# A change to a kernel

A Trainium2 kernel in Tile for eight cores. Each change is traced through the code before it is run; then its result is given, and at the end why.

## The inputs

From the reference program:

~~~python
D_MODEL = 1024
BATCH = 1
SEQ = 512
DEPTH = 2
GRID_W = 64
CTX_LEN = 256
N_MIXERS = 2
N_CONV_LAYERS = (DEPTH + 1) // 2
N_NA_LAYERS = DEPTH // 2
CONV_WIDTH = 31
NA_HEADS = 16
NA_HEAD_DIM = D_MODEL // NA_HEADS
NA_KH = 8
NA_KW = 16
NA_KB_W = 2 * NA_KW
NA_NCB = GRID_W // NA_KW
D_FF = ((8 * D_MODEL // 3 + 127) // 128) * 128
FFN_CONV_WIDTH = 3
N_MOD = 6
RMS_EPS = 1e-6
LN_EPS = 1e-5
NEG_INF = -1e30
kernel_name = 'hybrid_conv_natten_dit_block'
_drawn_inputs = setup_float32
def setup_float32(seed: int = 0) -> dict:
    key = jax.random.key(0)
    ks = iter(jax.random.split(key, 32))
    D, F = D_MODEL, D_FF
    def nrm(shape, s):
        return jax.random.normal(next(ks), shape, jnp.float32) * s
    def gain(shape):
        return 1.0 + nrm(shape, 0.05)
    return {
        'x': nrm((BATCH, SEQ, D), 1.0),
        'c': nrm((BATCH, D), 1.0),
        'ctx': nrm((BATCH, CTX_LEN, D), 1.0),
        'c_ctx': nrm((D,), 1.0),
        'mod_w': nrm((DEPTH, D, N_MOD * D), 0.5 * D ** -0.5),
        'mod_b': nrm((DEPTH, N_MOD * D), 0.02),
        'mix_pre_g': gain((DEPTH, D)),
        'mix_post_g': gain((DEPTH, D)),
        'ffn_pre_g': gain((DEPTH, D)),
        'ffn_post_g': gain((DEPTH, D)),
        'cv_w_pw1': nrm((N_CONV_LAYERS, D, 2 * D), D ** -0.5),
        'cv_b_pw1': nrm((N_CONV_LAYERS, 2 * D), 0.02),
        'cv_w_dw': nrm((N_CONV_LAYERS, CONV_WIDTH, D), CONV_WIDTH ** -0.5),
        'cv_b_dw': nrm((N_CONV_LAYERS, D), 0.02),
        'cv_ln_g': gain((N_CONV_LAYERS, D)),
        'cv_ln_b': nrm((N_CONV_LAYERS, D), 0.02),
        'cv_w_pw2': nrm((N_CONV_LAYERS, D, D), D ** -0.5),
        'cv_b_pw2': nrm((N_CONV_LAYERS, D), 0.02),
        'na_w_qkv': nrm((N_NA_LAYERS, D, 3 * D), D ** -0.5),
        'na_w_o': nrm((N_NA_LAYERS, D, D), D ** -0.5),
        'na_rpb': nrm((N_NA_LAYERS, NA_HEADS, 2 * NA_KH - 1, 2 * NA_KW - 1), 0.5),
        'ffn_w_up': nrm((DEPTH, D, 2 * F), D ** -0.5),
        'ffn_w_dw': nrm((DEPTH, FFN_CONV_WIDTH, F), FFN_CONV_WIDTH ** -0.5),
        'ffn_b_dw': nrm((DEPTH, F), 0.02),
        'ffn_w_down': nrm((DEPTH, F, D), F ** -0.5),
    }
def setup_float32(seed=0):
    import zlib
    import numpy as np
    out = dict(_drawn_inputs(seed))
    spreads = {}
    factors = {'mix_pre_g': 2.71,
     'mix_post_g': 2.726,
     'ffn_post_g': 2.815,
     'cv_b_pw1': 8.0,
     'cv_b_dw': 3.941,
     'cv_ln_g': 2.868,
     'cv_ln_b': 7.479,
     'cv_b_pw2': 4.441,
     'ffn_b_dw': 7.896}
    for name, (base, spread) in spreads.items():
        noise = np.random.default_rng([zlib.crc32(name.encode()), seed]).standard_normal(out[name].shape)
        drawn = base * np.exp(spread * noise) if base else spread * noise
        out[name] = jnp.asarray(drawn.astype(out[name].dtype))
    for name, factor in factors.items():
        out[name] = (out[name] * factor).astype(out[name].dtype)
    return out
def setup_inputs():
    return {k: jnp.asarray(v).astype(jnp.bfloat16) for k, v in setup_float32(0).items()}
~~~

## The kernel

This version passes the check below. Parts that the changes do not touch are left out, as marked.

~~~python
import numpy as np
import ml_dtypes
from concourse import mybir
from concourse.masks import make_identity
import concourse.bass as bass
BF = mybir.dt.bfloat16
F32 = mybir.dt.float32
A = mybir.AluOpType
AF = mybir.ActivationFunctionType
AX = mybir.AxisListType
G8 = [list(range(8))]
ALL = ("core_a", "core_b", "hbm")
KT = 8
def input_shard_spec():
    return {
        "x": (None, ALL, None),
        "ctx": (None, ALL, None),
        "cv_w_dw": (None, None, ALL),
        "cv_b_dw": (None, ALL),
        "ffn_w_dw": (None, None, ALL),
        "ffn_b_dw": (None, ALL),
        "ffn_w_down": (None, ALL, None),
        "na_rpb": (None, ALL, None, None),
    }
class St:
    def __init__(self, name, n, cond):
        self.name, self.n, self.N, self.c = name, n, 8 * n, cond
def kernel(tc, ins, outs):
    nc = tc.nc
    out = outs[0]
    ins = {k: v[:] for k, v in ins.items()}
    V, S, PE, GP, SP = nc.vector, nc.scalar, nc.tensor, nc.gpsimd, nc.sync
    lat, ctx = St("l", 64, 0), St("c", 32, 1)
# ... lines 34 to 45 left out
    with (
# ... lines 47 to 49 left out
        tc.tile_pool(name="dr", bufs=1, space=bass.MemoryType.DRAM) as drp,
        tc.sbuf_pool(name="wk", bufs=1) as wk,
        tc.manual_schedule(),
    ):
        def T(name, shape, dt=BF, tag=None):
            return sb.tile(shape, dt, name=name, tag=tag or name)
        def W(name, shape, dt=BF, tag=None, bufs=1):
            return wk.tile(shape, dt, name=name, tag=tag or name, bufs=bufs)
        def mm_ps(dt=F32):
            return pmm.tile([128, 512], dt, name="mmps", tag="mm")
        def sm_ps(dt=F32):
            return psm.tile([128, 512 if dt == F32 else 1024], dt, name="smps", tag="sm")
        identt = T("identt", [128, 128])
        make_identity(nc, identt[:])
        ident = identt[:]
        mod_w = ins["mod_w"]
        w1d = ins["cv_w_pw1"][0]
        def kp(ap):
            return ap.rearrange("(k p) c -> p k c", p=128)
        def krow(ap):
            return ap.rearrange("(k p) -> k p", p=128)
        SYNC = mybir.DependencyInfo(mybir.DependencyClass.Sync, mybir.DependencyReason.DATA)
        chain = []
        def gate(d, on):
            tc.add_manual_dep(d.ins, on.ins.name, SYNC, reason="load order")
        def load(dst, src, on=None):
            d = SP.dma_start(dst, src)
            if on is not None:
                gate(d, on)
            if len(chain) >= 3:
                gate(d, chain[-3])
            chain.append(d)
            return d
        crow = T("crow", [16, 128])
        xt = T("xt", [96, 1024])
        S.dma_start(xt[0:64], ins["x"][0])
        SP.dma_start(crow[0:8], krow(ins["c"][0]))
        SP.dma_start(crow[8:16], krow(ins["c_ctx"]))
        S.dma_start(xt[64:96], ins["ctx"][0])
        pid = SP.partition_id()
        mw0a = T("mw0a", [128, 8, 256])
        SP.dma_start(mw0a[:], kp(mod_w[0, :, bass.ds(pid * 256, 256)]))
        va = T("va", [2, 128])
        SP.dma_start(va[:], krow(ins["mod_b"][0, bass.ds(pid * 256, 256)]))
        w1 = T("w1", [128, 8, 256])
        SP.dma_start(w1[:, :, 128:256], kp(w1d[:, bass.ds(pid * 128 + 1024, 128)]))
        SP.dma_start(w1[:, :, 0:128], kp(w1d[:, bass.ds(pid * 128, 128)]))
        v2 = T("v2", [42, 128])
        SP.dma_start(v2[2:10], krow(ins["mix_pre_g"][0]))
        SP.dma_start(v2[10:41], ins["cv_w_dw"][0])
        SP.dma_start(v2[41:42], ins["cv_b_dw"])
        SP.dma_start(v2[0:2], ins["cv_b_pw1"][0].rearrange("(h q) -> h q", h=2)[:, bass.ds(pid * 128, 128)])
        ones = T("ones", [128, 128])
        V.memset(ones[:], 1.0 / 1024)
# ... lines 104 to 111 left out
        V.tensor_copy(sel[:], ident[0:8, 0:8].unsqueeze(2).to_broadcast([8, 8, 64]))
        wz = T("wz", [128, 512])
        V.memset(wz[:], 0.0)
        def warm(count, ps=None):
            ps = ps or sm_ps()
            for i in range(count):
                PE.matmul(ps[:], lhsT=wz[:, 0:128], rhs=wz[:], start=True, stop=True)
        def table(func, after, slot):
            w = after.shape[0]
            S.activation(dmy[0:w, slot:slot + 1], after, func, bias=eps_l[0:w, 0:1], scale=0.0)
        table(AF.Silu, eps_r[:, 0:1], 0)
        def bc_t(g, n):
            return g.unsqueeze(2).to_broadcast([128, 8, n])
        def bc_k(r, n):
            return r.unsqueeze(1).to_broadcast([128, 8, n])
        def mean_sq(st, sq):
            ps = sm_ps()
            for k in range(KT):
                PE.matmul(ps[:, 0:st.n], lhsT=ones[:], rhs=sq[:, k], start=(k == 0), stop=(k == KT - 1))
            return ps[:, 0:st.n]
        shared = {}
        def D(name, shape, dt=BF):
            t = T(name, shape, dt)
            shared[name] = t
            return t
        m0a = D("m0a", [128, 8, 2 * 2], F32)
        m0b = D("m0b", [128, 8, 4 * 2], F32)
        m1 = D("m1", [128, 8, 6 * 2], F32)
        for st in streams:
            st.xg = [D(f"xg{st.name}{h}", [128, 8, 4 * st.n]) for h in range(2)]
# ... lines 142 to 153 left out
        with tc.collective(replica_groups=G8, shared_outs=[t[:] for n, t in shared.items() if n[:4] not in ("ag2l", "rs1l", "fin1")], sems=len(shared)) as cc:
            sems = dict(zip(shared, cc.sems))
            def allgather(name, src):
                d = shared[name]
                inc = cc.remote_dma_broadcast_einops(d[:], src, remote_sem=sems[name], repeat="R p f -> S p R f")
                cc.wait_inc(sems[name], inc, acquire=[d[:]])
            def alltoall(name, src):
                d = shared[name]
                inc = cc.remote_dma_broadcast_einops(d[:], src, remote_sem=sems[name], rearrange="R p S f -> S p R f")
                cc.wait_inc(sems[name], inc, acquire=[d[:]])
            def kview(agt):
                per = 8 // len(agt)
                vs = [a[:].rearrange("p r (k t) -> p r k t", k=per) for a in agt]
                return [vs[k // per][:, :, k % per] for k in range(KT)]
            def kq(o, lhs, av, *qs):
                for q in qs:
                    for k in (2 * q, 2 * q + 1):
                        PE.matmul(o, lhsT=lhs(k), rhs=av[k], start=(k == 0), stop=(k == KT - 1))
            def khalf(o, lhs, av, h):
                kq(o, lhs, av, 2 * h, 2 * h + 1)
            cT_ps = sm_ps(BF)
            PE.transpose(cT_ps[:, 0:16], crow[:], ident[0:16, 0:16])
            cs = T("cs", [128, 8, 2])
            S.activation(cs[:].rearrange("p k c -> p c k"), cT_ps[:, 0:16].rearrange("p (c k) -> p c k", c=2), AF.Silu)
            xT = {}
            for st, t0, t1 in ((lat, 0, 64), (ctx, 64, 96)):
                xT_ps = sm_ps(BF)
                for k in range(KT):
                    PE.transpose(xT_ps[:, k * st.n:(k + 1) * st.n], xt[t0:t1, k * 128:(k + 1) * 128], ident[t0:t1, t0:t1])
                xT[st] = xT_ps[:, 0:8 * st.n].rearrange("p (k t) -> p k t", k=8)
            for st in streams:
# ... lines 185 to 187 left out
            for st in streams:
                st.x = T("x" + st.name, [128, 8, st.n], F32)
                V.tensor_copy(st.x[:], xT[st])
            def mods(w, ntile, mb, dst):
                ps = sm_ps()
                for j in range(ntile):
                    for k in range(KT):
                        PE.matmul(ps[:, 2 * j:2 * j + 2], lhsT=w[:, k, j * 128:(j + 1) * 128], rhs=cs[:, k],
                                  start=(k == 0), stop=(k == KT - 1))
                return lambda: mods_send(ps, ntile, mb, dst)
            def mods_send(ps, ntile, mb, dst):
                mo = T("mo" + dst, [128, ntile, 2], F32)
                V.tensor_tensor(mo[:], ps[:, 0:2 * ntile].rearrange("p (j c) -> p j c", c=2),
                                mb.unsqueeze(2).to_broadcast([128, ntile, 2]), op=A.add)
                allgather(dst, mo[:].rearrange("p j c -> p (j c)"))
            def sqrt_of(st, ss, eps):
                sd = W("lnv" + st.name, [128, st.n], F32)
                S.activation(sd[:], ss, AF.Sqrt, bias=eps[:, 0:1], scale=1.0)
                return sd
            def recip(st, sd):
                r = W("rst" + st.name, [128, st.n], F32)
                V.reciprocal(r[:], sd[:])
                return r
            sd = {lat: sqrt_of(lat, mean_sq(lat, lat.sq0), eps_r)}
            va_ps = sm_ps(BF)
            PE.transpose(va_ps[:, 0:2], va[:], ident[0:2, 0:2])
            vaT = T("vaT", [128, 2], F32)
            V.tensor_copy(vaT[:], va_ps[:, 0:2])
            send_m0a = mods(mw0a, 2, vaT[:], "m0a")
            def own_r(st):
                st.r0 = W("rsf" + st.name, [128, st.n], F32)
                V.reciprocal(st.r0[:], sd[st][:])
            def own(st):
                st.xn = T("xn" + st.name, [128, 8, st.n], tag="xn" + st.name)
                for h in range(2):
                    kk = slice(4 * h, 4 * h + 4)
                    st.sent = V.tensor_tensor(st.xn[:, kk], st.x[:, kk], st.r0[:].unsqueeze(1).to_broadcast([128, 4, st.n]), op=A.mult)
                    allgather(f"xg{st.name}{h}", st.xn[:, kk].rearrange("p k t -> p (k t)"))
            sd[ctx] = sqrt_of(ctx, mean_sq(ctx, ctx.sq0), eps_r)
# ... lines 227 to 231 left out
            table(AF.Sigmoid, sd[ctx][:, 0:1], 2)
            warm(5)
            v2T_ps = sm_ps(BF)
            PE.transpose(v2T_ps[:, 0:42], v2[:], ident[0:42, 0:42])
            v2T = T("v2T", [128, 42], F32)
            V.tensor_copy(v2T[:], v2T_ps[:, 0:42])
            warm(3)
            late = ctx.sent
            mw0b = T("mw0b", [128, 8, 512], tag="mw")
            for h in range(4):
                load(mw0b[:, 2 * h:2 * h + 2], kp(mod_w[0, 256 * h:256 * h + 256, bass.ds(pid * 512 + 2048, 512)]), late)
            v1 = T("v1", [90, 128])
            for i, nm in enumerate(["mix_pre_g", "mix_post_g", "ffn_pre_g", "ffn_post_g"]):
                SP.dma_start(v1[16 * i:16 * i + 16], ins[nm].rearrange("l (k p) -> (l k) p", p=128))
            for i, nm in enumerate(["cv_ln_g", "cv_ln_b"]):
                SP.dma_start(v1[64 + 8 * i:72 + 8 * i], krow(ins[nm][0]))
            SP.dma_start(v1[80:84], krow(ins["mod_b"][0, bass.ds(pid * 512 + 2048, 512)]))
            SP.dma_start(v1[84:90], krow(ins["mod_b"][1, bass.ds(pid * 768, 768)]))
            bpw2 = T("bpw2", [8, 128])
            SP.dma_start(bpw2[:], krow(ins["cv_b_pw2"][0]))
            wp2 = T("wp2", [128, 8, 1024], tag="wbig")
            for h in range(8):
                load(wp2[:, h], ins["cv_w_pw2"][0, 128 * h:128 * h + 128])
            v3 = T("v3", [8, 352])
            for l in range(2):
                SP.dma_start(v3[4 * l:4 * l + 3], ins["ffn_w_dw"][l])
                SP.dma_start(v3[4 * l + 3:4 * l + 4], ins["ffn_b_dw"][l:l + 1])
            def vec(i, l):
                return v1T[:, 16 * i + 8 * l:16 * i + 8 * l + 8]
            def mcol(m, i, c):
                return m[:].rearrange("p r (j c) -> p (r j) c", c=2)[:, 8 * i:8 * i + 8, c]
            sh1 = T("sh1", [128, 8, 2])
            V.tensor_copy(sh1[:], m0a[:].rearrange("p r (j c) -> p (r j) c", c=2)[:, 0:8])
            b1 = T("b1", [128, 2, 2], F32)
            b1_ps = sm_ps()
            for h in range(2):
                for k in range(KT):
                    PE.matmul(b1_ps[:, 2 * h:2 * h + 2], lhsT=w1[:, k, h * 128:(h + 1) * 128], rhs=sh1[:, k],
                              start=(k == 0), stop=(k == KT - 1))
            warm(2)
            for st in streams:
                st.g1 = T("g1" + st.name, [128, 8], F32)
                V.scalar_tensor_tensor(st.g1[:], mcol(m0a, 1, st.c), 1.0, v2T[:, 2:10], op0=A.add, op1=A.mult)
                st.w1 = T("w1" + st.name, [128, 8, 256])
            for k in range(KT):
                V.tensor_scalar(lat.w1[:, k], w1[:, k], lat.g1[:, k:k + 1], None, op0=A.mult)
            V.tensor_tensor(b1[:], b1_ps[:, 0:4].rearrange("p (h c) -> p h c", c=2),
                            v2T[:, 0:2].unsqueeze(2).to_broadcast([128, 2, 2]), op=A.add)
            for k in range(KT):
                V.tensor_scalar(ctx.w1[:, k], w1[:, k], ctx.g1[:, k:k + 1], None, op0=A.mult)
            NV = 7
# ... lines 283 to 287 left out
                    S.activation(dg[:, t], ident, AF.Copy, scale=v2T[:, 10 + t:11 + t])
            for st in streams:
                st.sxxe = T("sxxe" + st.name, [128, st.n], F32)
                GP.tensor_tensor(st.sxxe[:], sd[st][:], sd[st][:], op=A.mult)
            for st in streams:
                st.pa, st.pg = mm_ps(), mm_ps()
                st.av = kview(st.xg)
            def pw1(st, q):
                for h, p in ((1, st.pg), (0, st.pa)):
                    khalf(p[:, 0:st.N], lambda k: st.w1[:, k, h * 128:(h + 1) * 128], st.av, q)
            def glu1(st):
                N = st.N
                sg = W("sg" + st.name, [128, N], BF)
                S.activation(sg[:], st.pg[:, 0:N], AF.Sigmoid, bias=b1[:, 1, st.c:st.c + 1], scale=1.0)
                st.u = T("u" + st.name, [128, N + 30])
                V.memset(st.u[:, 0:15], 0.0)
                V.memset(st.u[:, N + 15:N + 30], 0.0)
                V.scalar_tensor_tensor(st.u[:, 15:15 + N], st.pa[:, 0:N], b1[:, 0, st.c:st.c + 1], sg[:], op0=A.add, op1=A.mult)
                return sg
            pw1(lat, 0)
            pw1(lat, 1)
            glu1(lat)
            for t in range(0, NV, 2):
                S.activation(dg[:, t], ident, AF.Copy, scale=v2T[:, 10 + t:11 + t])
            pw1(ctx, 0)
            def conv_mm(st, ts, t_first, t_last):
                for t in ts:
                    PE.matmul(st.pc[:, 0:st.N], lhsT=dg[:, t], rhs=st.u[:, t:t + st.N], start=(t == t_first), stop=(t == t_last))
            lat.pc, ctx.pc = mm_ps(), mm_ps()
            conv_mm(lat, range(NV, 31), NV, 30)
            pw1(ctx, 1)
            acc = W("cacc", [128, 512], F32, tag="ac", bufs=2)
            V.tensor_scalar(acc[:], lat.u[:, 0:512], v2T[:, 10:11], v2T[:, 41:42], op0=A.mult, op1=A.add)
            for t in range(1, NV):
                V.scalar_tensor_tensor(acc[:], lat.u[:, t:t + 512], v2T[:, 10 + t:11 + t], acc[:], op0=A.mult, op1=A.add)
            for st in streams:
                st.v = T("v" + st.name, [128, 8, st.n])
            lat.ev = V.tensor_tensor(lat.v[:].rearrange("p r t -> p (r t)"), lat.pc[:], acc[:], op=A.add)
            alltoall("vgl", lat.v[:])
            v1T_ps = sm_ps(BF)
            PE.transpose(v1T_ps[:, 0:90], v1[:], ident[0:90, 0:90])
            v1T = T("v1T", [128, 90], F32)
            V.tensor_copy(v1T[:], v1T_ps[:, 0:90])
            table(AF.Sqrt, glu1(ctx)[:, 0:1], 3)
            mods(mw0b, 4, v1T[:, 80:84], "m0b")()
            conv_mm(ctx, range(0, 8), 0, 30)
            gb = T("gb", [128, 2, 8, 64], tag="xgl0")
            for i in range(2):
                GP.tensor_copy(gb[:, i], v1T[:, 64 + 8 * i:72 + 8 * i].unsqueeze(2).to_broadcast([128, 8, 64]))
            wup, wdn = [], []
            def load_ffn(l, on):
                u = T(f"wup{l}", [128, 8, 704], tag="wup")
                for q in range(2):
                    for h in range(2):
                        load(u[:, 4 * q:4 * q + 4, 352 * h:352 * h + 352],
                             kp(ins["ffn_w_up"][l, 512 * q:512 * q + 512, bass.ds(pid * 352 + 2816 * h, 352)]), on)
                dn = T(f"wdn{l}", [128, 3, 1024], tag="wdn")
                for j in range(3):
                    w = 128 if j < 2 else 96
                    load(dn[0:w, j], ins["ffn_w_down"][l, 128 * j:128 * j + w])
                wup.append(u)
                wdn.append(dn)
            load_ffn(0, lat.ev)
            def coef(l, i, name, st, m, gi, plus1):
                t = T(name + str(l) + st.name, [128, 8], F32)
                if plus1:
                    V.scalar_tensor_tensor(t[:], mcol(m, i, st.c), 1.0, vec(gi, l), op0=A.add, op1=A.mult)
                else:
                    V.tensor_tensor(t[:], mcol(m, i, st.c), vec(gi, l), op=A.mult)
                return t
            def half(ap, h, n):
                return ap[:, 4 * h:4 * h + 4].unsqueeze(2).to_broadcast([128, 4, n])
            def rhalf(r, n):
                return r[:].unsqueeze(1).to_broadcast([128, 4, n])
            def ln_stats(st):
                st.sq = W("sq" + st.name, [128, 8, st.n], BF)
                S.activation(st.sq[:], st.vg[:], AF.Square)
                st.mu_ps = mean_sq(st, st.vg[:])
                st.ms_ps = mean_sq(st, st.sq)
            def ln1(st):
                n = st.n
                mu = W("mu" + st.name, [128, n], F32)
                V.tensor_copy(mu[:], st.mu_ps)
                m2 = W("m2" + st.name, [128, n], F32)
                V.tensor_tensor(m2[:], mu[:], mu[:], op=A.mult)
                V.tensor_tensor(m2[:], st.ms_ps, m2[:], op=A.subtract)
                mub = W("mub" + st.name, [128, n], BF)
                V.tensor_copy(mub[:], mu[:])
                st.lsd = sqrt_of(st, m2[:], eps_l)
                st.zb = W("zb" + st.name, [128, 8, n], BF, tag="xg" + st.name)
                V.tensor_tensor(st.zb[:], st.vg[:], bc_k(mub[:], n), op=A.subtract)
            def ln2(st):
                n = st.n
                r = recip(st, st.lsd)
                st.hh = W("hh" + st.name, [128, 8, n], BF)
                table(AF.Silu, st.lsd[:, 0:1], 6)
                for h in range(2):
                    kk = slice(4 * h, 4 * h + 4)
                    V.tensor_tensor(st.zb[:, kk], st.zb[:, kk], rhalf(r, n), op=A.mult)
                kk = slice(4, 8)
                V.tensor_tensor(st.zb[:, kk], st.zb[:, kk], gb[:, 0, kk, 0:n], op=A.mult)
                V.tensor_tensor(st.zb[:, kk], st.zb[:, kk], gb[:, 1, kk, 0:n], op=A.add)
            def ln3(st):
                for k in range(4):
                    S.activation(st.hh[:, k], st.zb[:, k], AF.Silu, scale=v1T[:, 64 + k:65 + k], bias=v1T[:, 72 + k:73 + k])
                S.activation(st.hh[:, 4:8], st.zb[:, 4:8], AF.Silu)
                table(AF.Sqrt, st.hh[:, 4, 0:1], 7)
            def pw2(st):
                n, hh = st.n, st.hh
                ys = [sm_ps()[:, 0:4 * n].rearrange("p (k t) -> p k t", k=4) for _ in range(2)]
                for g in range(2):
                    PE.matmul(ys[g], lhsT=bpw2[:], rhs=sel[:, 4 * g:4 * g + 4, 0:n], start=True, stop=False)
                for h in range(2):
                    for m in range(8):
                        for k in range(4 * h, 4 * h + 4):
                            PE.matmul(ys[m // 4][:, m % 4], lhsT=wp2[:, k, m * 128:(m + 1) * 128], rhs=hh[:, k], start=False, stop=(m % 4 == 3 and k == KT - 1))
                return ys
            def post_a(st, ys, gpost):
                n = st.n
                sq = W("sq" + st.name, [128, 8, n], BF)
                st.t = W("pt" + st.name, [128, 8, n], F32)
                ps = sm_ps()
                for h in range(2):
                    S.activation(sq[:, 4 * h:4 * h + 4], ys[h], AF.Square)
                    for k in range(4 * h, 4 * h + 4):
                        PE.matmul(ps[:, 0:n], lhsT=ones[:], rhs=sq[:, k], start=(k == 0), stop=(k == KT - 1))
                for h in range(2):
                    V.tensor_tensor(st.t[:, 4 * h:4 * h + 4], ys[h], half(gpost, h, n), op=A.mult)
                st.sd = sqrt_of(st, ps[:, 0:n], eps_r)
            def post_b(st, dst=None, hook=None):
                n = st.n
                r = recip(st, st.sd)
                for h in range(2):
                    kk = slice(4 * h, 4 * h + 4)
                    (GP if h else V).tensor_tensor(st.t[:, kk], st.t[:, kk], rhalf(r, n), op=A.mult)
                    V.tensor_tensor((dst or st.x)[:, kk], st.x[:, kk], st.t[:, kk], op=A.add)
                    if hook:
                        hook(h)
            def shift_tab(st, sh):
                t = W("shB" + st.name, [128, 8, st.n], BF)
                GP.tensor_copy(t[:], sh.unsqueeze(2).to_broadcast([128, 8, st.n]))
                st.shB = t
            def prep(st, gpost):
                st.gpost = gpost
                st.xg2 = W("xq" + st.name, [128, 8, st.n], BF)
                for h in range(2):
                    kk = slice(4 * h, 4 * h + 4)
                    GP.tensor_tensor(st.xg2[:, kk], st.x[:, kk], half(gpost, h, st.n), op=A.mult)
                st.g2 = W("g2" + st.name, [128, 8], BF)
                V.scalar_tensor_tensor(st.g2[:], gpost, 1.0 / 1024, gpost, op0=A.mult, op1=A.mult)
            def pp_init(st):
                n = st.n
                st.sq = W("sq" + st.name, [128, 8, n], BF)
                st.p = W("pp" + st.name, [128, 8, n], BF)
                st.t = W("pt" + st.name, [128, 8, n], F32)
                st.ys = [None, None]
                st.ms = mm_ps()[:, 0:n]
                st.stat = sm_ps()
                PE.matmul(st.stat[:, 0:2 * n], lhsT=wz[:, 0:128], rhs=wz[:, 0:2 * n], start=True, stop=False)
            def pp_sq(st, h):
                S.activation(st.sq[:, 4 * h:4 * h + 4], st.ys[h], AF.Square)
            def pp_p(st, h):
                kk = slice(4 * h, 4 * h + 4)
                V.tensor_tensor(st.p[:, kk], st.ys[h], st.xg2[:, kk], op=A.mult)
            def pp_t(st, h):
                V.tensor_tensor(st.t[:, 4 * h:4 * h + 4], st.ys[h], half(st.gpost, h, st.n), op=A.mult)
            def pp_mm(st, h, kind):
                o = st.stat[:, (kind - 1) * st.n:kind * st.n] if kind else st.ms
                for k in range(4 * h, 4 * h + 4):
                    lhs = (ones[:], st.g2[:, k:k + 1].to_broadcast([128, 128]), two[:, 0:1].to_broadcast([128, 128]))[kind]
                    PE.matmul(o, lhsT=lhs, rhs=(st.p if kind == 2 else st.sq)[:, k], start=(kind == 0 and k == 0), stop=(kind != 1 and k == KT - 1))
            def pp_sd(st):
                st.s1 = W("s1" + st.name, [128, st.n], F32)
                S.activation(st.s1[:], st.ms, AF.Sqrt, bias=eps_r[:, 0:1], scale=1.0)
                st.z = W("z" + st.name, [128, 8, st.n], F32)
                for h in range(2):
                    GP.tensor_tensor(st.z[:, 4 * h:4 * h + 4], st.x[:, 4 * h:4 * h + 4], rhalf(st.s1, st.n), op=A.mult)
            def pp_m(st):
                n = st.n
                m = W("mq" + st.name, [128, n], F32)
                c = W("mc" + st.name, [128, n], F32)
                V.scalar_tensor_tensor(m[:], st.ms, 1e-6, st.sxxe[:], op0=A.add, op1=A.mult)
                V.tensor_tensor(c[:], st.stat[:, n:2 * n], st.s1[:], op=A.mult)
                V.tensor_tensor(m[:], st.stat[:, 0:n], m[:], op=A.add)
                V.tensor_tensor(m[:], m[:], c[:], op=A.add)
                st.s2 = W("s2" + st.name, [128, n], F32)
                S.activation(st.s2[:], m[:], AF.Sqrt, bias=zero[:, 0:1], scale=1.0)
            def pp_z(st, h, eng):
                kk = slice(4 * h, 4 * h + 4)
                eng.tensor_tensor(st.z[:, kk], st.z[:, kk], st.t[:, kk], op=A.add)
            def pp_out(st, name, gpre, hooks=None, mid=None):
                n = st.n
                pp_z(st, 0, V)
                pp_z(st, 1, GP)
                zg = W("zg" + st.name, [128, 4, n], F32)
                GP.tensor_tensor(zg[:], st.z[:, 4:8], half(gpre, 1, n), op=A.mult)
                r = W("rst" + st.name, [128, n], F32)
                V.reciprocal(r[:], st.s2[:])
                xs = W("xg" + st.name, [128, 8, n], BF)
                a = T("a" + name, [128, 8, n], tag="xn" + st.name)
                nq = 4 if st is lat else 2
                per = 8 // nq
                def mul(k):
                    V.scalar_tensor_tensor(xs[:, k], st.z[:, k], gpre[:, k:k + 1], r[:], op0=A.mult, op1=A.mult)
                def add(q):
                    kk = slice(per * q, per * q + per)
                    st.sent = V.tensor_tensor(a[:, kk], xs[:, kk], st.shB[:, kk], op=A.add)
                for k in range(4):
                    mul(k)
                    if per == 2 and k == 2:
                        add(0)
                if mid:
                    mid()
                add(nq // 2 - 1)
                for q in range(nq // 2, nq):
                    V.tensor_tensor(xs[:, per * q:per * q + per], zg[:, per * q - 4:per * q + per - 4],
                                    r[:].unsqueeze(1).to_broadcast([128, per, n]), op=A.mult)
                for q in range(nq // 2, nq):
                    add(q)
                for q in range(nq):
                    if hooks and q == 2:
                        hooks[1]()
                    allgather(name + str(q), a[:, per * q:per * q + per].rearrange("p k t -> p (k t)"))
                    if hooks and q == 1:
                        hooks[0]()
            def pp_x(st, gpost=None):
                r = W("r1" + st.name, [128, st.n], F32)
                V.reciprocal(r[:], st.s1[:])
                for h in range(2):
                    GP.tensor_tensor(st.x[:, 4 * h:4 * h + 4], st.z[:, 4 * h:4 * h + 4], rhalf(r, st.n), op=A.mult)
                if gpost is not None:
                    GP.tensor_tensor(st.sxxe[:], st.s2[:], r[:], op=A.mult)
                    GP.tensor_tensor(st.sxxe[:], st.sxxe[:], st.sxxe[:], op=A.mult)
                    prep(st, gpost)
            def pp_all(st, ys, order=(0, 1), fill=None):
                st.ys = ys
                for h in (0, 1):
                    pp_sq(st, h)
                for h in order:
                    pp_p(st, h)
                pp_t(st, 0)
                if fill:
                    fill()
                for kind in range(3):
                    for h in range(2):
                        pp_mm(st, h, kind)
                    if kind == 0:
                        pp_sd(st)
            class Ffn:
                def __init__(self, st, l, agt, rst):
                    self.st, self.l, self.av, self.rst = st, l, kview(agt), rst
                    self.ge, self.h, self.p, self.bank = {}, {}, {}, {}
                    self.cps = st.cps
                def w(self, j):
                    return 128 if j < 2 else 96
                def mm(self, kind, j, qs=(0, 1, 2, 3)):
                    N, w, c = self.st.N, self.w(j), 352 * kind + 128 * j
                    if 0 in qs:
                        if self.st is ctx:
                            key, o = (2, 256 * kind) if j == 2 else (kind, 256 * j)
                            if key not in self.bank:
                                self.bank[key] = mm_ps()
                            self.p[kind, j] = self.bank[key][0:w, o:o + 256]
                        else:
                            self.p[kind, j] = mm_ps()[0:w]
                    kq(self.p[kind, j], lambda k: wup[self.l][:, k, c:c + w], self.av, *qs)
                def evac(self, j):
                    st, N, c0, w = self.st, self.st.N, 4 * self.l, self.w(j)
                    gp = W("gp" + st.name, [128, N + 2], BF, tag="gp", bufs=3)
                    V.memset(gp[:, 0:1], 0.0)
                    V.memset(gp[:, N + 1:N + 2], 0.0)
                    S.activation(gp[0:w, 1:N + 1], self.p[0, j], AF.Copy)
                    ac = W("ac" + st.name, [128, N], F32, tag="ac", bufs=2)
                    S.activation(ac[0:w], self.p[0, j], AF.Identity, scale=v3T[0:w, j, c0 + 1:c0 + 2], bias=v3T[0:w, j, c0 + 3:c0 + 4])
                    self.ge[j] = (gp, ac)
                def taps(self, j):
                    st, N, c0, w = self.st, self.st.N, 4 * self.l, self.w(j)
                    gp, ac = self.ge[j]
                    ge = W("ge" + st.name, [128, N], BF, tag="ge", bufs=3)
                    V.scalar_tensor_tensor(ac[0:w], gp[0:w, 0:N], v3T[0:w, j, c0:c0 + 1], ac[0:w], op0=A.mult, op1=A.add)
                    V.scalar_tensor_tensor(ge[0:w], gp[0:w, 2:2 + N], v3T[0:w, j, c0 + 2:c0 + 3], ac[0:w], op0=A.mult, op1=A.add)
                    self.ge[j] = ge
                def gelu(self, j):
                    w = self.w(j)
                    S.activation(self.ge[j][0:w], self.ge[j][0:w], AF.Gelu_apprx_tanh)
                def glu(self, j):
                    w = self.w(j)
                    h = W(f"h{j}" + self.st.name, [128, self.st.N], BF)
                    V.tensor_tensor(h[0:w], self.ge[j][0:w], self.p[1, j], op=A.mult)
                    self.h[j] = (h, w)
                def down_mm(self, c, late_j2=False):
                    N, cpm = self.st.N, self.cps[c]
                    self.snd = W("snd" + self.st.name, [128, 8, cpm, self.st.n], BF, tag="snd", bufs=4)
                    self.m0 = sum(self.cps[:c])
                    self.pd = []
                    pds = [mm_ps() for _ in range(cpm)]
                    def go(mi, js):
                        m = self.m0 + mi
                        for j in js:
                            h, w = self.h[j]
                            PE.matmul(pds[mi][:, 0:N], lhsT=wdn[self.l][0:w, j, m * 128:(m + 1) * 128], rhs=h[0:w], start=(j == 0), stop=(j == 2))
                    if late_j2:
                        for mi in range(cpm):
# ... lines 591 to 593 left out
                    self.pd = [pd[:, 0:N].rearrange("p (r t) -> p r t", r=8) for pd in pds]
                def down_ev(self, mi, on_v):
                    if on_v:
                        V.tensor_copy(self.snd[:, :, mi], self.pd[mi])
                    else:
                        S.activation(self.snd[:, :, mi], self.pd[mi], AF.Copy)
                def down_send(self, c):
                    alltoall(self.rst[c], self.snd[:].rearrange("p r m t -> p r (m t)"))
                def down(self, c, late_j2=False):
                    self.down_mm(c, late_j2)
                    for mi in range(self.cps[c]):
                        self.down_ev(mi, (self.m0 + mi) % 2 == 0)
                    self.down_send(c)
                def reduce(self, h):
                    st, n = self.st, self.st.n
                    pf = sm_ps()
                    o, m = 0, 0
                    for c, cp in enumerate(self.cps):
                        if m // 4 == h:
                            d = shared[self.rst[c]]
                            for R in range(8):
                                PE.matmul(pf[:, o:o + cp * n], lhsT=ident, rhs=d[:, R], start=(R == 0), stop=(R == 7))
                            o += cp * n
                        m += cp
                    return pf[:, 0:4 * n].rearrange("p (k t) -> p k t", t=n)
            ln_stats(lat)
            ln1(lat)
            conv_mm(ctx, range(8, 31), 0, 30)
            ln2(lat)
            ln3(lat)
            V.tensor_scalar(ctx.v[:].rearrange("p r t -> p (r t)"), ctx.pc[:, 0:256], v2T[:, 41:42], None, op0=A.add)
            alltoall("vgc", ctx.v[:])
            v3T = T("v3T", [128, 3, 8], F32)
            v3T_ps = sm_ps(BF)
            for j in range(3):
                w = 128 if j < 2 else 96
                PE.transpose(v3T_ps[0:w, 8 * j:8 * j + 8], v3[:, j * 128:j * 128 + w], ident[0:8, 0:8])
            for st in streams:
                st.gpost1 = coef(0, 0, "gpo1", st, m0b, 1, False)
                st.gpre2 = coef(0, 2, "gpr2", st, m0b, 2, True)
                st.gpost2 = coef(0, 3, "gpo2", st, m0b, 3, False)
                shift_tab(st, mcol(m0b, 1, st.c))
                prep(st, st.gpost1[:])
            V.tensor_copy(v3T[:, 0:2].rearrange("p a b -> p (a b)"), v3T_ps[:, 0:16])
            V.tensor_copy(v3T[0:96, 2], v3T_ps[0:96, 16:24])
            y = pw2(lat)
            pp_init(lat)
            pp_all(lat, y)
            pp_m(lat)
            pp_t(lat, 1)
            warm(3)
            ln_stats(ctx)
            warm(7)
            pp_out(lat, "ag0l", lat.gpre2[:])
            ln1(ctx)
            ln2(ctx)
            ln3(ctx)
            pp_x(lat, lat.gpost2[:])
            cst = T("cst", [128, 896])
            load(cst[:], consts_d[:], lat.sent)
            anti = cst[:, 0:128]
            rp = T("rp", [30, 64])
            V.memset(rp[:], 0.0)
            SP.dma_start(rp[:, 16:47], ins["na_rpb"][0].rearrange("h a b -> (h a) b"))
            rscr = drp.tile([2, 15, 64], BF, name="rscr")
            SP.dma_start(rscr[:].rearrange("h a b -> (h a) b"), rp[:])
            wide = T("wide", [128, 2, 8, 48])
            base = rscr[:]
            for h in range(2):
                for r in range(8):
                    src = bass.AP(tensor=base.tensor, offset=base.offset + h * 960 + r * 64,
                                  ap=[[1, 16], [64, 8], [1, 48]])
                    SP.dma_start(wide[16 * r:16 * r + 16, h], src)
            mw1 = T("mw1", [128, 8, 768], tag="mw")
            for h in range(4):
                load(mw1[:, 2 * h:2 * h + 2], kp(mod_w[1, 256 * h:256 * h + 256, bass.ds(pid * 768, 768)]))
            fl = Ffn(lat, 0, lat.ag[0], [f"rs0l{i}" for i in range(5)])
            fc = Ffn(ctx, 0, ctx.ag[0], [f"rs0c{i}" for i in range(2)])
            warm(4)
            for q in range(2):
                fl.mm(0, 0, (q,))
                fl.mm(0, 1, (q,))
            fl.mm(0, 0, (2, 3))
            fl.mm(0, 1, (2, 3))
            y = pw2(ctx)
            fl.evac(0)
            fl.taps(0)
            fl.evac(1)
            pp_init(ctx)
            pp_all(ctx, y, fill=lambda: fl.mm(0, 2))
            pp_m(ctx)
            pp_t(ctx, 1)
            pp_out(ctx, "ag0c", ctx.gpre2[:])
            fl.mm(1, 0)
            fl.evac(2)
            fl.taps(1)
            pp_x(ctx, ctx.gpost2[:])
            wqkv = T("wqkv", [128, 8, 384], tag="dg")
            for h in range(3):
                load(wqkv[:, :, h * 128:(h + 1) * 128], kp(ins["na_w_qkv"][0, :, bass.ds(pid * 128 + 1024 * h, 128)]), ctx.sent)
            table(AF.Gelu_apprx_tanh, ctx.s2[:, 0:1], 4)
            fl.taps(2)
            fl.mm(1, 1)
            for j in range(3):
                fl.gelu(j)
            fl.glu(0)
            fl.glu(1)
            fl.mm(1, 2)
            fl.glu(2)
            fc.mm(0, 0)
            fc.evac(0)
            fl.down(0)
            fc.taps(0)
            fc.mm(0, 1)
            fc.evac(1)
            fl.down(1)
            fc.gelu(0)
            fc.taps(1)
            fc.mm(0, 2)
            fc.evac(2)
            fl.down(2)
            fc.gelu(1)
            fc.taps(2)
            fl.down(3)
            fc.gelu(2)
            fl.down(4)
            table(AF.Sqrt, fc.ge[2][0:96, 0:1], 5)
            pp_init(lat)
            send_m1 = mods(mw1, 6, v1T[:, 84:90], "m1")
            send_m1()
            lat.ys[0] = fl.reduce(0)
            pp_sq(lat, 0)
            pp_p(lat, 0)
            pp_t(lat, 0)
            lat.ys[1] = fl.reduce(1)
            pp_sq(lat, 1)
            pp_p(lat, 1)
            pp_t(lat, 1)
            pp_mm(lat, 0, 0)
            pp_mm(lat, 0, 1)
            pp_mm(lat, 0, 2)
            fc.mm(1, 0, (0,))
            pp_mm(lat, 1, 0)
            pp_sd(lat)
            pp_mm(lat, 1, 1)
            pp_mm(lat, 1, 2)
            pp_m(lat)
            for st in streams:
                st.gp1 = coef(1, 1, "gpr1", st, m1, 0, True)
            shift_tab(lat, mcol(m1, 0, 0))
            fc.mm(1, 0, (1, 2, 3))
            fc.mm(1, 1)
            fc.mm(1, 2)
            def send_c0():
                fc.down_send(0)
                fc.down_mm(1)
            def send_c1():
                for mi in range(4):
                    fc.down_ev(mi, mi % 2 == 0)
                fc.down_send(1)
                warm(4)
            def glus():
                fc.glu(0)
                fc.glu(1)
                fc.glu(2)
                fc.down_mm(0)
                for mi in range(4):
                    fc.down_ev(mi, False)
            pp_out(lat, "ag1l", lat.gp1[:], (send_c0, send_c1), glus)
            gpost1 = coef(1, 2, "gpo1b", lat, m1, 1, False)
            shift_tab(ctx, mcol(m1, 0, 1))
            pp_x(lat, gpost1[:])
            btm = T("btm", [128, 2, 3, 256])
            for v, off in enumerate([16, 8, 0]):
                for h in range(2):
                    V.tensor_tensor(btm[:, h, v].rearrange("p (k j) -> p k j", k=8), wide[:, h, :, off:off + 32],
                                    cst[:, 128 + 256 * v:384 + 256 * v].rearrange("p (k j) -> p k j", k=8), op=A.add)
            al = kview(lat.ag[1])
            ac_ = kview(ctx.ag[1])
            att = T("att", [128, 2048], tag="xgl0")
            att1 = T("att1", [128, 2048], tag="xgl1")
            qz = att[:, 0:1024].rearrange("p (h f) -> p h f", h=2)
            V.memset(qz[64:128, 0], 0.0)
            V.memset(qz[0:64, 1], 0.0)
            kT_ = att[:, 1024:1536]
            kc = att[:, 1536:1792]
            vl = att1[:, 0:1024].rearrange("p (a b) -> p a b", a=8)
            vc = att[:, 1792:2048].rearrange("p (a b) -> p a b", a=2)
            vT = att1[:, 1024:2048].rearrange("p (b r c) -> p b r c", b=4, r=8)
            kst = [0, 8, 24, 32]
            def wsl(o):
                return lambda k: wqkv[:, k, o * 128:(o + 1) * 128]
            def blk(ap):
                return ap.rearrange("p (r b c) -> p b r c", b=4, c=16)
            pq, pk, pv = mm_ps(), mm_ps(), mm_ps()
            kq(pq[:], wsl(0), al, 0)
            kq(pk[:], wsl(1), al, 0)
            pp_init(ctx)
            ctx.ys[0] = fc.reduce(0)
            pp_sq(ctx, 0)
            pp_p(ctx, 0)
            pp_t(ctx, 0)
            kq(pq[:], wsl(0), al, 1)
            ctx.ys[1] = fc.reduce(1)
            pp_sq(ctx, 1)
            pp_p(ctx, 1)
            pp_t(ctx, 1)
            for h in range(2):
                pp_mm(ctx, h, 0)
            pp_sd(ctx)
            for kind in (1, 2):
                for h in range(2):
                    pp_mm(ctx, h, kind)
            pp_m(ctx)
            kq(pk[:], wsl(1), al, 1)
            khalf(pv[:], wsl(2), al, 0)
            khalf(pq[:], wsl(0), al, 1)
            khalf(pk[:], wsl(1), al, 1)
            pp_out(ctx, "ag1c", ctx.gp1[:])
            wo = T("wo", [128, 8, 1024], tag="wbig")
            for h in range(8):
                load(wo[:, h], ins["na_w_o"][0, 128 * h:128 * h + 128], ctx.sent)
            gpre2 = coef(1, 4, "gpr2b", lat, m1, 2, True)
            gpost2 = coef(1, 5, "gpo2b", lat, m1, 3, False)
            S.activation(qz[64:128, 1].rearrange("p (b r c) -> p b r c", b=4, r=8), blk(pq[64:128]), AF.Copy, scale=0.125)
            S.activation(kT_[:], pk[:], AF.Copy)
            V.tensor_scalar(qz[0:64, 0].rearrange("p (b r c) -> p b r c", b=4, r=8), blk(pq[0:64]), 0.125, None, op0=A.mult)
            table(AF.Exp, ctx.s2[:, 0:1], 4)
            khalf(pv[:], wsl(2), al, 1)
            load_ffn(1, ctx.sent)
            pvv = pv[:].rearrange("p (r c) -> p r c", c=64)
            for n4 in range(4):
                V.tensor_copy(vT[:, n4], pvv[:, :, kst[n4]:kst[n4] + 32])
            pkv = mm_ps()
            for h in range(2):
                khalf(pkv[:, 0:256], wsl(1), ac_, h)
            S.activation(kc[:], pkv[:, 0:256], AF.Copy)
            vcT = T("vcT", [128, 256])
            oT = T("oT", [128, 8, 64])
            kv = kT_[:].rearrange("p (r c) -> p r c", c=64)
            U = {}
            def score_mm(u):
                n4, h = u // 2, u % 2
                lq = qz[:, h, n4 * 128:(n4 + 1) * 128]
                ps_ = mm_ps()
                PE.matmul(ps_[:, 0:256], lhsT=lq, rhs=kv[:, :, kst[n4]:kst[n4] + 32], start=True, stop=False)
                PE.matmul(ps_[:, 0:256], lhsT=anti, rhs=btm[:, h, (0, 1, 1, 2)[n4]], start=False, stop=True)
                PE.matmul(ps_[:, 256:512], lhsT=lq, rhs=kc[:], start=True, stop=True)
                U[u] = ps_
            def rmax(u):
                ps_ = U[u]
                nm = W("nm", [128, 1], F32, bufs=4)
                V.tensor_reduce(nm[:], ps_[:], axis=AX.X, op=A.max, negate=True)
                U[u] = [ps_, nm]
            def expo(u):
                ps_, nm = U[u]
                pr = W("pr", [128, 512], BF, bufs=4)
                sm_ = W("sume", [128, 1], F32, bufs=4)
                S.activation(pr[:], ps_[:], AF.Exp, bias=nm[:, 0:1], scale=1.0, accum_out=sm_[:])
                U[u] = [pr, sm_]
            def norm(u):
                rs_ = W("rsum", [128, 1], F32, bufs=4)
                V.reciprocal(rs_[:], U[u][1][:])
                dgr = W("dgr", [128, 128], BF, bufs=4)
                V.tensor_scalar(dgr[:], ident, rs_[:, 0:1], None, op0=A.mult)
                U[u].append(dgr)
            def trans(u):
                pr, _, dgr = U[u]
                pts = [mm_ps(), sm_ps()] if u == 7 else [mm_ps()]
                per = 4 // len(pts)
                for b in range(4):
                    PE.matmul(pts[b // per][:, (b % per) * 128:(b % per + 1) * 128], lhsT=pr[:, b * 128:(b + 1) * 128], rhs=dgr[:], start=True, stop=True)
                U[u] = pts
            def evac_p(u):
                pts = U[u]
                pT = W("pT", [128, 4, 128], BF, bufs=3)
                f = pT[:].rearrange("p a b -> p (a b)")
                if len(pts) == 2:
                    S.activation(f[:, 0:256], pts[0][:, 0:256], AF.Copy)
                    V.tensor_copy(f[:, 256:512], pts[1][:, 0:256])
                elif u in (2, 5):
                    V.tensor_copy(f, pts[0][:])
                else:
                    S.activation(f, pts[0][:], AF.Copy)
                U[u] = pT
            def pv_out(u):
                n4, h = u // 2, u % 2
                pT = U[u]
                if h == 0:
                    U["po"] = sm_ps()
                po = U["po"]
                hp = slice(64 * h, 64 * h + 64)
                for b in range(4):
                    lv = vl[:, 2 * n4 + b] if b < 2 else vc[:, b - 2]
                    PE.matmul(po[hp, 0:128], lhsT=lv[:, hp], rhs=pT[:, b], start=(b == 0), stop=(b == 3))
                if h == 1:
                    V.tensor_copy(oT[:, :, n4 * 16:n4 * 16 + 16], po[:, 0:128].rearrange("p (r c) -> p r c", r=8))
            score_mm(0)
            rmax(0)
            score_mm(1)
            pt8 = sm_ps(BF)
            vTf = vT[:].rearrange("p b r c -> p (b r c)")
            for g in range(8):
                PE.transpose(pt8[:, g * 128:(g + 1) * 128], vTf[:, g * 128:(g + 1) * 128], ident)
            expo(0)
            rmax(1)
# ... lines 900 to 910 left out
            score_mm(3)
            pt2 = sm_ps(BF)
            for g in range(2):
                PE.transpose(pt2[:, g * 128:(g + 1) * 128], vcT[:, g * 128:(g + 1) * 128], ident)
            V.tensor_copy(vc[:].rearrange("p a b -> p (a b)"), pt2[:, 0:256])
            for i in range(3, 12):
# ... lines 917 to 933 left out
            alltoall("og", oT[:])
            warm(8)
            shift_tab(lat, mcol(m1, 3, 0))
            pp_init(lat)
            for h in range(2):
                y = sm_ps()[:, 0:256].rearrange("p (k t) -> p k t", k=4)
                for m in range(4 * h, 4 * h + 4):
                    for k in range(KT):
                        PE.matmul(y[:, m % 4], lhsT=wo[:, k, m * 128:(m + 1) * 128], rhs=og[:, k], start=(k == 0), stop=(k == KT - 1))
                lat.ys[h] = y
                pp_sq(lat, h)
# ... lines 945 to 953 left out
            table(AF.Gelu_apprx_tanh, lat.s2[:, 0:1], 4)
            warm(12)
            pp_out(lat, "ag2l", gpre2[:])
            pp_x(lat)
# ... lines 958 to 985 left out
            def send_half(h):
                hp = slice(64 * h, 64 * h + 64)
                xo_ps = sm_ps(BF)
                for k in range(4):
                    PE.transpose(xo_ps[hp, k * 128:(k + 1) * 128], xb[:, 4 * h + k], ident)
                S.activation(xo[hp], xo_ps[hp, 0:512], AF.Copy)
                inc = cc.remote_dma_broadcast_einops(fin[hp], xo[hp], remote_sem=sems[f"fin{h}"], repeat="R p f -> S p R f")
                cc.wait_inc(sems[f"fin{h}"], inc, acquire=[fin[hp]])
# ... lines 994 to 997 left out
~~~

## The check

Each version is built for the chip and then run in the instruction-level simulator with its race detector on. The run must end, and the outputs must be finite and agree with the reference within bounds. A version can fail by a data race, a semaphore race, a deadlock, NaN or inf, wrong values, a read of memory that it has not written, or a refusal by the build. The simulator fills memory that was never written with NaN and refuses most reads of bytes that still belong to an earlier tile. Tile gives a tile its slot at its first write; tiles of one tag take their slots in the order in which the code first writes them, while other ready work may be reordered; a deadlock over slots is found when the kernel is built.

## Change 1, to the kernel above

~~~diff
--- before.py
+++ after.py
@@ -335,19 +335,23 @@
             for i in range(2):
                 GP.tensor_copy(gb[:, i], v1T[:, 64 + 8 * i:72 + 8 * i].unsqueeze(2).to_broadcast([128, 8, 64]))
             wup, wdn = [], []
-            def load_ffn(l, on):
+            def load_up(l, on):
                 u = T(f"wup{l}", [128, 8, 704], tag="wup")
                 for q in range(2):
                     for h in range(2):
                         load(u[:, 4 * q:4 * q + 4, 352 * h:352 * h + 352],
                              kp(ins["ffn_w_up"][l, 512 * q:512 * q + 512, bass.ds(pid * 352 + 2816 * h, 352)]), on)
+                wup.append(u)
+            def load_dn(l, on):
                 dn = T(f"wdn{l}", [128, 3, 1024], tag="wdn")
                 for j in range(3):
                     w = 128 if j < 2 else 96
-                    load(dn[0:w, j], ins["ffn_w_down"][l, 128 * j:128 * j + w])
-                wup.append(u)
+                    load(dn[0:w, j], ins["ffn_w_down"][l, 128 * j:128 * j + w], on)
                 wdn.append(dn)
-            load_ffn(0, lat.ev)
+            load_up(0, lat.ev)
+            mw1 = T("mw1", [128, 8, 768], tag="mw")
+            for h in range(4):
+                load(mw1[:, 2 * h:2 * h + 2], kp(mod_w[1, 256 * h:256 * h + 256, bass.ds(pid * 768, 768)]))
             def coef(l, i, name, st, m, gi, plus1):
                 t = T(name + str(l) + st.name, [128, 8], F32)
                 if plus1:
@@ -641,16 +645,32 @@
             pp_all(lat, y)
             pp_m(lat)
             pp_t(lat, 1)
-            warm(3)
+            m1_ps, wps = mm_ps(), mm_ps()
+            PE.matmul(m1_ps[:, 0:12], lhsT=wz[:, 0:128], rhs=wz[:, 0:12], start=True, stop=False)
+            def mods1(h):
+                for j in range(6):
+                    for k in (2 * h, 2 * h + 1):
+                        PE.matmul(m1_ps[:, 2 * j:2 * j + 2], lhsT=mw1[:, k, j * 128:(j + 1) * 128], rhs=cs[:, k],
+                                  start=False, stop=(j == 5 and k == KT - 1))
+            warm(2, wps)
+            mods1(0)
             ln_stats(ctx)
-            warm(7)
+            warm(1, wps)
+            mods1(1)
+            warm(1, wps)
+            mods1(2)
+            warm(2, wps)
+            mods1(3)
+            warm(4, wps)
             pp_out(lat, "ag0l", lat.gpre2[:])
+            mods_send(m1_ps, 6, v1T[:, 84:90], "m1")
             ln1(ctx)
             ln2(ctx)
             ln3(ctx)
             pp_x(lat, lat.gpost2[:])
             cst = T("cst", [128, 896])
             load(cst[:], consts_d[:], lat.sent)
+            load_dn(0, lat.sent)
             anti = cst[:, 0:128]
             rp = T("rp", [30, 64])
             V.memset(rp[:], 0.0)
@@ -664,9 +684,6 @@
                     src = bass.AP(tensor=base.tensor, offset=base.offset + h * 960 + r * 64,
                                   ap=[[1, 16], [64, 8], [1, 48]])
                     SP.dma_start(wide[16 * r:16 * r + 16, h], src)
-            mw1 = T("mw1", [128, 8, 768], tag="mw")
-            for h in range(4):
-                load(mw1[:, 2 * h:2 * h + 2], kp(mod_w[1, 256 * h:256 * h + 256, bass.ds(pid * 768, 768)]))
             fl = Ffn(lat, 0, lat.ag[0], [f"rs0l{i}" for i in range(5)])
             fc = Ffn(ctx, 0, ctx.ag[0], [f"rs0c{i}" for i in range(2)])
             warm(4)
@@ -719,8 +736,6 @@
             fl.down(4)
             table(AF.Sqrt, fc.ge[2][0:96, 0:1], 5)
             pp_init(lat)
-            send_m1 = mods(mw1, 6, v1T[:, 84:90], "m1")
-            send_m1()
             lat.ys[0] = fl.reduce(0)
             pp_sq(lat, 0)
             pp_p(lat, 0)
@@ -820,7 +835,8 @@
             V.tensor_scalar(qz[0:64, 0].rearrange("p (b r c) -> p b r c", b=4, r=8), blk(pq[0:64]), 0.125, None, op0=A.mult)
             table(AF.Exp, ctx.s2[:, 0:1], 4)
             khalf(pv[:], wsl(2), al, 1)
-            load_ffn(1, ctx.sent)
+            load_up(1, ctx.sent)
+            load_dn(1, ctx.sent)
             pvv = pv[:].rearrange("p (r c) -> p r c", c=64)
             for n4 in range(4):
                 V.tensor_copy(vT[:, n4], pvv[:, :, kst[n4]:kst[n4] + 32])
~~~

### Trace

1. The diff, hunk by hunk.
 - Hunk 1 splits `load_ffn` into `load_up` (tag `wup`) and `load_dn` (tag `wdn`), gives the down loads the gate `on`, and moves the tile `mw1` (tag `mw`) and its four loads up behind `load_up(0, lat.ev)`.
 - Hunk 2 replaces `warm(3)` and `warm(7)` with two `mm` PSUM tiles, `m1_ps` and `wps`, a zeroing matmul, four partial products `mods1(h)` and warms into `wps`. It sends `m1` after `pp_out(lat, "ag0l", ...)` and adds `load_dn(0, lat.sent)` after the load of `cst`.
 - Hunk 3 removes the old loads of `mw1`.
 - Hunk 4 removes `mods(mw1, ...)` and its send after the second `pp_init(lat)`.
 - Hunk 5 calls `load_up(1, ctx.sent)` and `load_dn(1, ctx.sent)`.

2. The names of hunk 1. Does each list have its entry before use? `wup.append(u)` runs in `load_up(0)`, and `wdn.append(dn)` in `load_dn(0, lat.sent)`, before `fl = Ffn(...)`. The first index `wdn[self.l]` is in `down_mm`, called from `fl.down(0)`. At l=1 both appends run in order, giving index 1. `wdn` keeps its row bounds: j=0 and 1 write rows 0:128, j=2 writes rows 0:96, and the reader takes `wdn[self.l][0:w, j, ...]` with w=96 at j=2. The lines left out of `down_mm` are not needed for this.

3. The slot of tag `mw`. Can `mw1` overwrite `mw0b` while it is read? The reader of `mw0b` is `mods(mw0b, 4, v1T[:, 80:84], "m0b")()`, written before `conv_mm(ctx, range(0, 8), 0, 30)` and so before the new loads. The first write of `mw1` therefore comes after all readers of `mw0b` in code order, and Tile makes the load wait for that release. `mw0b` is [128, 8, 512] and `mw1` [128, 8, 768]; both versions hold both under one tag, so the size of the slot stays.

4. Can that wait close a cycle? SP stops at `mw1[:, 0:2]` until PE has finished the m0b products. Those need `mw0b` (SP loads earlier in the queue, gated on `late = ctx.sent`), `cs`, and a PSUM slot. PE before that point needs `lat.u`, `w1`, `v1` and `dg`, none loaded by SP after `mw1`. The chain gates point backwards: load h of `mw1` waits for `chain[-3]`; for h=0 that is the second of the four `wup0` loads, for h=3 it is `mw1`'s load 0. `wup0` waits for `lat.ev`, a vector instruction already written. No edge leads forward.

5. The gate of `load_dn(0, lat.sent)`. Which instruction is `lat.sent` there? `pp_out(lat, "ag0l", ...)` has run, so it is the last `add(q)` with q=3. That vector instruction waits for nothing behind `wdn0` on SP: its inputs are `xs`, from `zg` and `r`, and `shB`, from m0b. The load of `cst` already carries the same gate. The first reader `fl.down(0)` comes later, and the tile dependency on the loads holds it.

6. Does `load_dn(1, ctx.sent)` meet `wdn0` still in use? The last reader of `wdn[0]` is `fc.down_mm(1)` in `send_c0`, called inside `pp_out(lat, "ag1l", ...)`, earlier than hunk 5. `ctx.sent` there is from `pp_out(ctx, "ag1c", ...)`, also earlier.

7. The accumulation into `m1_ps`. The first instruction is `PE.matmul(m1_ps[:, 0:12], lhsT=wz[:, 0:128], rhs=wz[:, 0:12], start=True, stop=False)`, with `wz` memset to 0. It writes zeros in 12 columns on all 128 partitions. The Trainium skill says a first matmul clears the written bits over the whole bank in the quadrants it writes and sets those of its output columns; later ones add where the bit is set. Trip h=0: j=0..5, k=0,1 go to columns 0:2 to 10:12 with `start=False`, so each adds. Trip h=1 takes k=2,3; trip h=3 takes k=6,7. Each column pair gets all eight k once. No further `start=True` goes into that tile, since the warms between name `wps`.

8. Could `wps` and `m1_ps` be one bank? Two live tiles never share a bank, so the `start=True` of `warm(2, wps)` clears another bank's bits. `ps = ps or sm_ps()`: should a tile test false, a fresh `sm` tile would be taken, which is again another bank. `warm` reads only `wz`, and writes `ps[:]` of 512 fp32, one bank.

9. Is the missing `stop` on columns 0:10 a trouble? `stop` is True only at j=5, k=7. The Trainium skill says the last flag has no observable effect on hardware. The vector read of `m1_ps` is ordered after the PE writes by the tile dependency.

10. Slots of tag `mm`. The count of banks stands in lines left out, but a lower bound follows: `fc.down_mm(0)` takes `pds = [mm_ps() for _ in range(cpm)]` with cpm=4, as the loops `for mi in range(4)` evacuate four before the send, so at least four exist. At the change `pp_init(lat)` has taken `lat.ms`; `m1_ps` and `wps` make three. `ctx.pc` and `lat.pc` were read earlier by the vector lines for `ctx.v` and `lat.ev`. Then `fl.mm(0, 0)` and `fl.mm(0, 1)` need two. `lat.ms` is last read in `pp_m(lat)`, `wps` ends at `warm(4, wps)`, and `m1_ps` ends in `mods_send`, all written before `fl.mm`. PE at `fl.mm` may wait for these, but none of them waits for `fl.mm`. First writes follow allocation order: `m1_ps`, then `wps`.

11. Tag `sm`: the two warms no longer take a tile there, so `ln_stats(ctx)` with `mu_ps` and `ms_ps` has less pressure than before.

12. Operands of `mods1`. `mw1[:, k, j*128:(j+1)*128]` reaches 768 at j=5, the width of the tile. `cs[:, k]` is [128, 2] BF16 and matches the two output columns. Loads h cover k=2h and 2h+1, matching the trips. `wz`, `cs` and `v1T` were written long before under their own tags.

13. PE now stops at `mods1(0)` until the first load of `mw1` has landed, and at each later trip until its own load has. Does `mw1` need a result of later PE work? Step 4 lists its waits: m0b products, `lat.ev`, earlier loads. All precede. `pp_out(lat)` uses `stat`, written by PE before `m1_ps`, so the vector queue is not held through PE either.

14. The send of `m1`. `mods_send` writes `mom1` (own tag) on VectorE from `m1_ps[:, 0:12]` plus `v1T[:, 84:90]` as [128, 6, 2]: legal with one PSUM input. `allgather("m1", ...)` happens once, since hunk 4 removes the other, so its semaphore gets the same single increment and wait. `m1` has its own tag and is in `shared_outs`; nothing reads it before `coef(1, 1, "gpr1", ...)`, later than the wait. All eight cores run the same order, and no core's send of `m1` depends on work after its own wait.

15. The removed block in hunk 4 held PE and an `sm` slot only. `table(AF.Sqrt, ...)` and `pp_init(lat)` around it do not use `m1`. The order of summation for m1 stays over k, in fp32, with an added zero, so values do not move.

16. Weighing. No fault was met. The riskiest new access is the interleaved accumulation in `m1_ps` among the warms; the zeroing `start=True` matmul over 0:12 and the separate tile `wps` close it. The next is the earlier overwrite of `mw0b`, closed by `mods(mw0b, ...)()` standing before the new loads. The remaining uncertainty is the unseen bank count and pool lines. The forecast is a pass.

Verdict before the run: it passes the check (chance of passing: 88 in 100).

### Result

The version passed the check.

## Why change 1 passed

A near version deadlocked:

~~~text
concourse.bass_interp.DeadlockException: Deadlock detected!
Tile smps_815 (needed by I-816, InstMatmult from kernel.py::118) is waiting for a slot of tag 'sm' of pool 'sm' (bufs=3); all of that tag's slots are held by smps_778, smps_797, smps_806.
If the tiles on a line above must be live at the same time, raise bufs= for their tag or give some of them another tag.
Core 0, ins I-817, InstMatmult from kernel.py::653 deadlocked waiting for instruction I-816, InstMatmult from kernel.py::118 to start in instruction I-817
Core 0, ins I-818, InstMatmult from kernel.py::653 deadlocked waiting for instruction I-817, InstMatmult from kernel.py::653 to start in instruction I-818
[cut]
~~~

From that version to this one:

~~~diff
--- before.py
+++ after.py
@@ -646,5 +646,5 @@
             pp_m(lat)
             pp_t(lat, 1)
-            m1_ps = sm_ps()
+            m1_ps, wps = mm_ps(), mm_ps()
             PE.matmul(m1_ps[:, 0:12], lhsT=wz[:, 0:128], rhs=wz[:, 0:12], start=True, stop=False)
             def mods1(h):
@@ -653,14 +653,14 @@
                         PE.matmul(m1_ps[:, 2 * j:2 * j + 2], lhsT=mw1[:, k, j * 128:(j + 1) * 128], rhs=cs[:, k],
                                   start=False, stop=(j == 5 and k == KT - 1))
-            warm(2)
+            warm(2, wps)
             mods1(0)
             ln_stats(ctx)
-            warm(1)
+            warm(1, wps)
             mods1(1)
-            warm(1)
+            warm(1, wps)
             mods1(2)
-            warm(2)
+            warm(2, wps)
             mods1(3)
-            warm(4)
+            warm(4, wps)
             pp_out(lat, "ag0l", lat.gpre2[:])
             mods_send(m1_ps, 6, v1T[:, 84:90], "m1")
~~~

The weak place is the PSUM slots of tag `sm` between `pp_init(lat)` and `ln1(ctx)`. What keeps it right is `m1_ps, wps = mm_ps(), mm_ps()`, with every following `warm` given `wps`.

In the near version `m1_ps = sm_ps()` stayed live until `mods_send`. `ln_stats(ctx)` adds `mu_ps` and `ms_ps`, first read in `ln1(ctx)`. The message gives `bufs=3` and names three held tiles, and the numbers fit these three. Each step of nine, from 797 to 806 and from 806 to 815, is one tile and the eight matmuls of one `mean_sq`. The nineteen from 778 to 797 are the tile `m1_ps`, its zeroing matmul, the tile and two matmuls of `warm(2)`, the twelve matmuls of `mods1(0)`, and the tile and activation of `st.sq`. The blocked instruction I-816 is the matmul of `warm`. I-817, a `mods1` matmul, follows it directly, so it is the first `warm(1)`.

That warm needs a fourth slot. `m1_ps` is freed only after `mods1(3)`, which stands behind the warm on PE. `mu_ps` and `ms_ps` are freed by vector work that follows `mods_send`, which itself waits for `mods1(3)`. The cycle is closed.

In the passing version the warms take no `sm` slot and `m1_ps` sits in `mm`. `lat.ms` is last read in `pp_m(lat)`, and `m1_ps` and `wps` end before `fl.mm`. The message decides the slot count and the code decides the lifetimes.

On a chip. No chip run of this version is shown, and a pass in the simulator leaves that open.

The trace in hindsight. Steps 10 and 11 decided it: the `mm` lifetimes end before `fl.mm`, and the warms leave `sm`. Step 11 gave it one line without counting live `sm` tiles, and step 16 ranked the accumulation as riskiest instead.

Step 8 closed the `ps or sm_ps()` doubt on banks only. A false test would take `sm` tiles while only `mu_ps` and `ms_ps` are held there, so a slot would remain.

Step 13 said that `pp_out(lat)` uses `stat` and that the vector queue is not held through PE. `stat` is last read in `pp_m(lat)`, and `mods_send`, behind `pp_out`, does hold VectorE until `mods1(3)`; that is the edge that closed the cycle in the near version.

Step 14, "same single increment": eight senders add 2 each, 16 in all, or 32 for a Shared destination. Step 15, "held PE and an `sm` slot only": it also held the vector add in `mods_send` and the send.

Step 10 rested partly on the unseen `mm` count, and its "at least four exist" does not follow: each `down_ev` reads one tile of `pds` without waiting for the next, so a slot could be reused within the four. The pass settles that slot doubt.

To carry over. When a change interleaves a long-lived PSUM accumulator with fillers that take tiles of a tag, count the live tiles of that tag at each filler, and check whether any release lies behind the filler on its own engine.
